# A change to a kernel

A Trainium2 kernel in raw Bass. Each change is traced through the code before it is run; then its result is given, and at the end why.

## The inputs

From the reference program:

~~~python
D_MODEL = 1024
BATCH = 1
SEQ = 512
DEPTH = 1
POOL_WIDTH = D_MODEL // 2
POOL_WINDOWS = (2, 4, 8, 16)
N_POOL_GROUPS = len(POOL_WINDOWS)
POOL_GROUP = POOL_WIDTH // N_POOL_GROUPS
HEAD_DIM = 64
N_HEADS = (D_MODEL // 2) // HEAD_DIM
N_KV = 2
HEADS_PER_KV = N_HEADS // N_KV
Q_WIDTH = N_HEADS * HEAD_DIM
KV_WIDTH = N_KV * HEAD_DIM
CMP_STRIDE = 16
CMP_BLOCK = 2 * CMP_STRIDE
CMP_HIDDEN = 4 * HEAD_DIM
SLC_BLOCK = 64
N_SELECT = 16
WINDOW = 512
Q_BLOCK = SLC_BLOCK
ALIBI_MAX = 8.0
MIX_SIZES = (POOL_WIDTH, Q_WIDTH, KV_WIDTH, KV_WIDTH, KV_WIDTH, KV_WIDTH, KV_WIDTH, KV_WIDTH, 3 * N_HEADS, 2 * D_MODEL)
MIX_IN = sum(MIX_SIZES)
V_SLOTS = (3, 5, 7)
D_FF = 2816
ALPHA = (2.0 * DEPTH) ** 0.25
BETA = (8.0 * DEPTH) ** -0.25
LN_EPS = 1e-5
NEG = -1e30
FORCE = 1e9
kernel_name = 'hybrid_pool_nsa_macaron_block'
~~~

The reference program's inputs, by name, type and shape:

~~~text
x: float32 [1, 512, 1024]
c: float32 [1, 1024]
ln_in_g: float32 [1024]
ln_in_b: float32 [1024]
w_ada: float32 [1, 1024, 9216]
b_ada: float32 [1, 9216]
ffn1_w_in: float32 [1, 1024, 5632]
ffn1_w_out: float32 [1, 2816, 1024]
ln1_g: float32 [1, 1024]
ln1_b: float32 [1, 1024]
w_mix_in: float32 [1, 1024, 3864]
pool_w: float32 [1, 4, 128, 128]
pool_scale: float32 [1, 512]
cmp_pos_k: float32 [1, 32, 64]
cmp_k_w1: float32 [1, 2048, 256]
cmp_k_w2: float32 [1, 256, 64]
cmp_pos_v: float32 [1, 32, 64]
cmp_v_w1: float32 [1, 2048, 256]
cmp_v_w2: float32 [1, 256, 64]
w_branch_a: float32 [1, 512, 1024]
w_branch_b: float32 [1, 512, 1024]
w_mix_out: float32 [1, 1024, 1024]
ln2_g: float32 [1, 1024]
ln2_b: float32 [1, 1024]
ffn2_w_in: float32 [1, 1024, 5632]
ffn2_w_out: float32 [1, 2816, 1024]
ln3_g: float32 [1, 1024]
ln3_b: float32 [1, 1024]
~~~

## The kernel

This version passes the check below. Parts that the changes do not touch are left out, as marked.

~~~python
import math
from contextlib import ExitStack
import numpy as np
import concourse.bass as bass
from concourse import mybir
F32 = mybir.dt.float32
F32R = mybir.dt.float32r
ALU = mybir.AluOpType
ACT = mybir.ActivationFunctionType
AX = mybir.AxisListType
P = 128
D = 1024
T = 512
KT = D // P
TT = T // P
F = 2816
FT = F // P
HEADS, HEAD = 8, 64
GROUPS = 2
HPG = HEADS // GROUPS
STRIDE = 16
N_CMP = T // STRIDE - 1
CROWS = 32 + N_CMP
CPAD = 32
HID_T = 2
PAIRS = 16
WINDOWS = (2, 4, 8, 16)
NEG = -1e30
EPS = 1e-5
ALPHA = 2.0 ** 0.25
GELU_A, GELU_B = math.sqrt(2.0 / math.pi), 0.044715
OUT_SPLIT = (8, 7, 7)
IN_PANELS = 2 * FT
OUT_PANELS = 3 * KT
MIX = ["kc", "vc", "u0", "u1", "u2", "u3", "gate", "q0", "q1", "q2", "q3", "kslc", "kwin",
       "vslc", "vwin", "poolw"]
MIX8 = [n for n in MIX if n != "poolw"]
B_FFN1 = 0
B_MIX = B_FFN1 + IN_PANELS + OUT_PANELS
B_BRANCH = B_MIX + len(MIX)
B_MIXOUT = B_BRANCH + 3 * KT
B_FFN2 = B_MIXOUT + KT
N_PANELS = B_FFN2 + IN_PANELS + OUT_PANELS
assert B_MIX % 4 == 0 and B_FFN2 % 4 == 0
C_BADA, C_LNG, C_LNB, C_PSCALE, C_C = 0, 72, 104, 136, 140
N_COLS = 148
LNS = 4
P_OFF = [0, 128, 384, 768]
P_LEN = 1280
PAIR_UNITS = [(j, br) for j in range(HPG) for br in range(2)]
NPU = len(PAIR_UNITS)
TURNS = [(0, (0, 1)), (1, (0, 1)), (2, (0,)), (2, (1,)), (3, (0,)), (3, (1,))]
TURN_BANK = [4, 5, 7]
PT_T = 3 * P
PT_LEN = 13 * P
O_BANK = 6
FIRST = 6
FIRST_LOADS = [("p", 0), ("a", 0), ("a", 1), ("a", 2), ("a", 3), ("p", 1), ("a", 4), ("a", 5), ("p", 2), ("a", 6),
               ("a", 7), ("p", 3), ("p", 4), ("p", 5), ("p", 6)]
FIRST_SPLITS = [[2], [3], [4], [5], [], [6], [], []]
AHEAD = 4
FIRST_BANK = [6, 7, 4, 5, 6, 7, 6, 7]
POOL_NORM = 5
LAST_ORDER = [0, 1, 5, 2, 3, 6, 4, 7]
SBUF_BASE = 16512
O_X = SBUF_BASE
O_HHI = O_X + 4 * KT * T
O_HLO = O_HHI + 4 * KT * T
O_RAW = O_HLO + 4 * KT * T
O_WHI = O_RAW + 2 * 4096
O_WLO = O_WHI + 4 * 4096
O_ADARAW = O_WLO + 4 * 4096
O_ACC = O_ADARAW + 3 * 2048
O_SCR = O_ACC + 3 * 4096
O_REGION = O_SCR + 4 * 2048
O_CONST = O_REGION + 2 * FT * 4 * T
def need(eng, sem, value):
    if not isinstance(value, int) or value > 0:
        eng.wait_ge(sem, value)
def build(nc, xT, cols, ada_w, ada1, ffn_in, ffn_out, mix_w, pool_w, branch_w, mixout_w,
          w1, w2, pos, ident_in, dist_in, cbias_in, cmask_in, icnt_in, out):
    with ExitStack() as ctx:
        def at(name, shape, offset, dt=F32):
            return nc.alloc_sbuf_tensor_at(name, shape, dt, offset=offset)
        ctx.enter_context(nc.sbuf_tensor("whole", [P, 53200], F32))
        X = at("X", [P, KT, T], O_X)
# ... lines 87 to 92 left out
        acc = at("acc", [P, 3, 1024], O_ACC)
        scr = at("scr", [P, 4, T], O_SCR)
        hbuf = at("hbuf", [P, KT, T], O_REGION + 20480)
        act_hi = at("act_hi", [P, FT, T], O_REGION, F32R)
        act_lo = at("act_lo", [P, FT, T], O_REGION + FT * 2048, F32R)
        ada_first = [at(f"ada_first{k}", [P, KT, 2 * P], O_REGION + (8192 * k if k < 2 else 20480 + 8192 * k))
                     for k in range(KT)]
        R = O_REGION
        cpad = at("cpad", [P, KT, 32], R + 86016)
        arow = at("arow", [P, KT, 2 * P], O_ACC)
        sqsum = at("sqsum", [P, T], R + 16384)
        pick = at("pick", [P, 2], R + 89088)
        first_b = at("first_b", [P, 8], R + 89600)
        qT = at("qT", [P, 4, T], R)
        kT = at("kT", [P, 2, T], R + 8192)
        V = at("V", [P, 2, TT, P], R + 12288)
        vT = at("vT", [P, 2, T], R + 16384)
        w1v = at("w1v", [P, PAIRS, 256], R)
        blocks = at("blocks", [P, 4, PAIRS // 2, 64], R + 20480)
        PT = at("PT", [P, 2, 2, PT_LEN], O_ADARAW)
        Pr = at("Pr", [P, 2, 2, P_LEN], R + 20480)
        pads = at("pads", [P, 4, 528], R + 30720)
        hidden = at("hidden", [P, 4, 64], R + 39168)
        cbias = at("cbias", [P, TT, HEADS, N_CMP], R + 40960)
        PcT = at("PcT", [P, GROUPS, T], R + 40960)
        dist = at("dist", [P, T], R + 45056)
        abias = [at("abias0", [P, 2, T], R + 47104), at("abias1", [P, 2, T], R + 16384)]
        Pc = at("Pc", [P, TT, HEADS, CPAD], R + 51200)
        cmask = at("cmask", [P, TT, CPAD], R + 55296)
        G = at("G", [P, TT, 24], R + 55808)
        nmax = at("nmax", [P, 64], R + 56192)
        psumv = at("psumv", [P, 64], R + 56448)
        pscl = at("pscl", [P, 64], R + 56704)
        cst = at("cst", [P, 3, 32], R + 56960)
        pool_hi = at("pool_hi", [P, 4, T], R + 57344, F32R)
        pool_lo = at("pool_lo", [P, 4, T], R + 65536, F32R)
        o_hi = at("o_hi", [P, 4, T], R + 73728, F32R)
        o_lo = at("o_lo", [P, 4, T], R + 81920, F32R)
        w1k = at("w1k", [P, PAIRS, 256], R + 73728)
        mixed_hi = at("mixed_hi", [P, KT, T], R, F32R)
        mixed_lo = at("mixed_lo", [P, KT, T], R + 16384, F32R)
        tab = at("tab", [P, 2, 2, T], R + 32768)
        o = O_CONST
        ident = at("ident", [P, P], o)
        ones = at("ones", [P, P], o + 512)
        VC = at("VC", [P, P], o + 1024)
# ... lines 139 to 141 left out
        cact = at("cact", [P, 8], o + 2624)
        posv = at("posv", [P, 2, PAIRS], o + 2688)
        w2s = at("w2s", [P, 2, HID_T, HEAD], o + 2816)
        icnt = at("icnt", [P, 4, 16], o + 3840)
# ... lines 146 to 149 left out
        psum = ctx.enter_context(nc.psum_tensor("psum", [P, 8, T], F32))
        def bank(n, w=T):
            return psum[:, n, 0:w]
        def sem(name):
            return ctx.enter_context(nc.semaphore(name))
# ... lines 155 to 222 left out
        cmp_act = sem("cmp_act")
# ... lines 224 to 254 left out
        ADA_BASE = {1: 0, "mix": 48, 2: 96}
        N_ADA = {1: 6, "mix": 6, 2: 2}
        ADA_CHUNK = {1: 2, "mix": 5, 2: 8}
        ADA_SLOT = {1: [0, 0, 0], "mix": [16, 16, 16], 2: [32, 32, 32]}
        def ada_slot_count(phase, step, q):
            per = 2 if N_ADA[phase] == 6 else 1
            return ADA_SLOT[phase][q % 3] + per * step + q // 3 + 1
        def in_base(n):
            return B_FFN1 if n == 1 else B_FFN2
        def chunk_base(n):
            return 0 if n == 1 else FT
        @block.sync
        def _(sp):
            def panel(p, src, width=1024, slot=None):
                need(sp, split_done, p - 1)
                sp.dma_start(raw[:, slot, 0:width], src).then_inc(raw_landed[slot], 16)
            def ada_unit(phase, step, q):
                u = ADA_BASE[phase] + N_ADA[phase] * step + q
                need(sp, ada_used, u - (2 if N_ADA[phase] == 6 else 1))
                col = (ADA_CHUNK[phase] + q // 2) * 1024 + (q % 2) * 512
                sp.dma_start(ada_raw[:, q % 3, :], ada_w[step, :, col:col + 512]).then_inc(
                    ada_landed[q % 3], 16)
            def feed_forward(n):
                base = in_base(n)
                def step(it, with_ada, with_panels=True):
                    for j in range(4):
                        c = 2 * it + 2 + j // 2
                        if with_panels:
                            panel(base + 4 * it + 4 + j, ffn_in[n - 1, c, j % 2, :, :], slot=j % 2)
                        if with_ada:
                            per = N_ADA[n]
                            for q in ([0, 1], [2], [3, 4], [5])[j]:
                                if q < per:
                                    ada_unit(n, it, q)
# ... lines 289 to 322 left out
            def branch_panel(i):
                m, j = divmod(i, 3)
                if m < KT:
                    src = branch_w[m, :, :] if j == 2 else mix_w[k8 + 2 * m + j, :, :]
                    panel(B_BRANCH + i, src, slot=(B_BRANCH + i) % 2)
# ... lines 328 to 344 left out
        def _(gp):
            gp.memset(ones[:, :], 1.0).then_inc(memset_done, 1)
            gp.memset(cpad[:, :, :], 0.0).then_inc(memset_done, 1)
            def split(p, slot):
                gp.wait_ge(split_hi, p + 1)
                gp.tensor_tensor(w_lo[:, slot, :], raw[:, slot % 2, :], w_hi[:, slot, :].bitcast(F32),
                                 ALU.subtract).then_inc(split_done, 1)
# ... lines 352 to 364 left out
            def alibi(j):
                if j >= 2:
                    gp.wait_ge(shifted, 16 * (j - 1))
                if j == 1:
                    gp.wait_ge(v_turned, 2)
                for hd in range(2):
                    gp.tensor_scalar(abias[j % 2][:, hd, :], dist[:, :], 2.0 ** -(HPG * hd + j + 1), None,
                                     ALU.mult).then_inc(bias_made, 1)
            def normalize(u):
                gp.wait_ge(scales_made, 2 * u + 1)
                for t in range(TT - 1):
                    for hd in range(2):
                        n = 8 * u + 2 * t + hd
                        pr = Pr[:, u % 2, hd, P_OFF[t]:P_OFF[t] + P * (t + 1)]
                        gp.tensor_scalar(pr, pr, pscl[:, n:n + 1], None, ALU.mult).then_inc(probs_pool, 1)
# ... lines 380 to 404 left out
            for m in range(POOL_NORM, KT):
                gp.wait_ge(rows_copied, 2 * 1 + 1)
                gp.tensor_tensor(X[:, m, :], X[:, m, :], scr[:, 2, :], ALU.mult).then_inc(pool_scaled, 1)
                gp.wait_ge(rows_copied, 2 * 1 + 2)
                gp.wait_ge(pool_scaled, m - POOL_NORM + 1)
                gp.tensor_tensor(X[:, m, :], X[:, m, :], scr[:, 3, :], ALU.subtract).then_inc(xhat_pool, 1)
        @block.tensor
        def _(pe):
            def product(o_, wslot, kk, xh, xl, first, last):
                ws = slice(kk * P, (kk + 1) * P)
                pe.matmul(o_, w_hi[:, wslot, ws], xh, start=first, stop=False)
                pe.matmul(o_, w_hi[:, wslot, ws], xl, start=False, stop=False)
                return pe.matmul(o_, w_lo[:, wslot, ws], xh, start=False, stop=last)
            def panel_over_h(p, wslot, b, h_wait=None):
                pe.wait_ge(split_done, p + 1)
                for k in range(KT):
                    if h_wait is not None:
                        pe.wait_ge(h_split, h_wait + k + 1)
                    ins = product(bank(b), wslot, k, h_hi[:, k, :], h_lo[:, k, :], k == 0, k == KT - 1)
                ins.then_inc(panels_used, 1)
            def turn_modulation(s, b, taken):
                need(pe, ada_taken, taken)
                for m in range(8):
                    ins = pe.transpose(psum[:, b + m // 4, (m % 4) * P:(m % 4) * P + P],
                                       acc[:, s, m * P:(m + 1) * P], ident[:, :])
                ins.then_inc(ada_cols, 1)
            def first_modulation_rows(k):
                b = FIRST_BANK[k]
                pe.wait_ge(ada0_landed[k], 16)
                if k == 0:
                    pe.wait_ge(cpad_made, 1)
                if k >= AHEAD:
                    pe.wait_ge(first_mod, k - AHEAD + 1 if k < 6 else k - 1)
                for r in range(KT):
                    q = r % 4
                    ins = pe.matmul(psum[32 * q:32 * q + 32, b, 0:2 * P], cpad[:, r, :],
                                    ada_first[k][:, r, :], start=(r < 4), stop=(r >= 4))
                ins.then_inc(first_rows, 1)
            def first_modulation_cols(k):
                b = FIRST_BANK[k]
                pe.wait_ge(first_rows_taken, k + 1)
                for i in range(2):
                    ins = pe.matmul(psum[:, b, 2 * P + 2 * i:2 * P + 2 * i + 2], arow[:, k, P * i:P * i + P],
                                    ones[:, 0:2], start=True, stop=True)
                ins.then_inc(first_cols, 1)
            def first_norm():
                for m in range(KT):
                    if m % 2 == 0:
                        pe.wait_ge(x_landed[m // 2], 16)
                    q = 32 * (m % 2)
                    pe.matmul(psum[q:q + 32, 0, :], ones[:, 0:32], X[:, m, :], start=(m < 2), stop=(m >= 6))
                    pe.wait_ge(x_squared if m % 2 else sq_done, m // 2 + 1)
                    ins = pe.matmul(psum[64 + q:96 + q, 0, :], ones[:, 0:32], hbuf[:, m, :],
                                    start=(m < 2), stop=(m >= 6))
                ins.then_inc(x_summed, 1)
            def first_norm_columns():
                pe.wait_ge(pick_made, 5)
                pe.wait_ge(x_sums_taken, 1)
                for t in range(TT):
                    ins = pe.matmul(psum[:, 1, 2 * t:2 * t + 2], sqsum[:, t * P:(t + 1) * P], pick[:, :],
                                    start=True, stop=True)
                ins.then_inc(x_stats, 1)
            def first_norm_row(i):
                pe.wait_ge(stats_small, i + 1)
                for t in range(TT):
                    ins = pe.matmul(psum[:, 2 + i, t * P:(t + 1) * P], st[:, (0, 5)[i], t:t + 1].broadcast_to([P, P]),
                                    ident[:, :], start=True, stop=True)
                ins.then_inc(rows_ready, 1)
            def norm_stats(L):
                for i, added in enumerate((s_added, q_added)):
                    pe.wait_ge(added, 7 * L)
                    for t in range(TT):
                        ins = pe.transpose(psum[:, 6 + i, t * P:(t + 1) * P],
                                           scr[:, i, t * P:(t + 1) * P], ident[:, :])
                    ins.then_inc(stats_ready, 1)
                for i in range(2):
                    pe.wait_ge(rows_made, 2 * L - 1 + i)
                    pe.matmul(bank(6 + i), ones[:, :], scr[:, i, :], start=True, stop=True).then_inc(rows_ready, 1)
            def feed_forward(n):
                base, cb = in_base(n), chunk_base(n)
                def chunk(it, c2, b, taken=None):
                    c = 2 * it + c2
                    need(pe, hidden_made, cb + c - 1 if taken is None else taken)
                    for gu in range(2):
                        panel_over_h(base + 2 * c + gu, 2 * c2 + gu, b + gu)
# ... lines 490 to 550 left out
                first_modulation_rows(k)
                first_modulation_cols(k)
            feed_forward(1)
            pidx = {name: B_MIX + i for i, name in enumerate(MIX)}
            def k8_panel(name, h_wait=None):
                n = MIX8.index(name)
                b = n % 2
                if n in (2, 3):
                    pe.wait_ge(kv_blocks, 4 * (n - 1))
                if n > 3:
                    pe.wait_ge(act_evac, n - 3)
                p = pidx[name]
                panel_over_h(p, p % 4, b, h_wait)
            k8_panel("kc", 8)
            for name in ("vc", "u0", "u1", "u2", "u3"):
                k8_panel(name)
            pe.wait_ge(mixc_landed, 16 * 5)
            pe.wait_ge(kv_blocks, 8)
            for kv in range(2):
                for i in range(PAIRS):
                    half = i // 8
                    ins = pe.matmul(psum[0:CROWS, 2, 256 * kv:256 * kv + 256],
                                    blocks[:, 2 * kv + half, i % 8, half:half + CROWS], (w1k, w1v)[kv][:, i, :],
                                    start=(i == 0), stop=(i == PAIRS - 1))
            ins.then_inc(cmp_hidden, 1)
            k8_panel("gate")
            pe.wait_ge(cmp_act, 1)
            for n in range(4):
                ins = pe.transpose(psum[:, 3, 64 * n:64 * n + CROWS], scr[0:CROWS, 0, P * n:P * n + P],
                                   ident[0:CROWS, 0:CROWS])
            ins.then_inc(cmp_turned, 1)
            k8_panel("q0")
            pe.wait_ge(cmp_hidden_T, 1)
            for g in range(GROUPS):
                for kt in range(HID_T):
                    pe.matmul(psum[64 * g:64 * g + 64, 2, 0:N_CMP], w2s[:, 0, kt, :],
                              hidden[:, kt, 32 * g:32 * g + N_CMP], start=(kt == 0), stop=(kt == 1))
            for g in range(GROUPS):
                for kt in range(HID_T):
                    ins = pe.matmul(psum[0:31, 2, 64 + 64 * g:128 + 64 * g],
                                    hidden[:, 2 + kt, 32 * g:32 * g + N_CMP], w2s[:, 1, kt, :],
                                    start=(kt == 0), stop=(kt == 1))
            ins.then_inc(cmp_kv, 1)
            pe.wait_ge(act_evac, MIX8.index("gate") - 1)
            for t in range(TT):
                ins = pe.transpose(psum[:, 4, P * t:P * t + P], vT[:, 0, t * P:(t + 1) * P], ident[:, :])
            ins.then_inc(gates_T, 1)
            for name in ("q1", "q2", "q3"):
                k8_panel(name)
            pe.wait_ge(cmp_kv_taken, 2)
            pe.wait_ge(act_evac, MIX8.index("q3") - 1)
            for t in range(TT):
                for j in range(HPG):
                    col = ((t % 2) * HPG + j) * 2 * N_CMP
                    ins = pe.matmul(psum[:, 6 + t // 2, col:col + 2 * N_CMP], qT[:, j, t * P:(t + 1) * P],
                                    kcB[:, :], start=True, stop=True)
                if t % 2:
                    ins.then_inc(cmp_scored, 1)
            k8_panel("kslc")
# ... lines 610 to 763 left out
        def _(act):
            chain = [0]
            def link(ins):
                chain[0] += 1
                ins.then_inc(act_chain, 1)
                act.wait_ge(act_chain, chain[0])
            def split(p, slot, filled):
                act.wait_ge(raw_landed[slot % 2], 16 * filled)
                need(act, panels_used, p - 3)
                act.activation(w_hi[:, slot, :], raw[:, slot % 2, :], ACT.Copy).then_inc(split_hi, 1)
            todo = [0]
            def split_before(used):
                while todo[0] < min(used + 3, N_PANELS):
                    p = todo[0]
                    split(p, p % 4, p // 2 + 1)
                    todo[0] += 1
            def wait_used(used):
                split_before(used)
                act.wait_ge(panels_used, used)
            def square(L, m):
                act.wait_ge(z_done, 8 * (L - 1) + m + 1)
                if m >= 2:
                    act.wait_ge(q_added, 7 * (L - 1) + max(m - 2, 1))
                act.activation(scr[:, 2 + m % 2, :], X[:, m, :], ACT.Square).then_inc(sq_done, 1)
            def first_row(k):
                act.wait_ge(first_rows, k + 1)
                act.activation(arow[:, k, :], psum[:, FIRST_BANK[k], 0:2 * P],
                               ACT.Copy).then_inc(first_rows_taken, 1)
            def norm(L):
# ... lines 793 to 798 left out
                if L == 3:
                    for i in range(2):
                        act.wait_ge(rows_ready, 2 * L + i + 1)
                        act.activation(scr[:, 2 + i, :], bank(6 + i), ACT.Copy).then_inc(rows_copied, 1)
                if L:
                    act.wait_ge(mod_ready, L + 1)
                if L < 3:
                    def make_h(m):
                        act.wait_ge(xhat_done, 8 * L + m + 1)
                        if L == 0:
                            act.wait_ge(first_mod, m + 1)
                        act.activation(hbuf[:, m, :], X[:, m, :], ACT.Identity,
                                       bias=mod[:, 1, m:m + 1], scale=mod[:, 0, m:m + 1]).then_inc(h_made, 1)
                    def make_hi(m):
                        act.wait_ge(h_made, 8 * L + m)
                        act.activation(h_hi[:, m, :], hbuf[:, m, :], ACT.Copy).then_inc(h_hi_done, 1)
                    if L == 0:
                        act.wait_ge(scaled, 1)
                        act.activation(scr[:, 2, :], bank(2), ACT.Copy).then_inc(rows_copied, 1)
                        act.wait_ge(xhat_done, 1)
                        act.wait_ge(first_mod, 1)
                        act.activation(h_hi[:, 0, :], X[:, 0, :], ACT.Identity,
                                       bias=mod[:, 1, 0:1], scale=mod[:, 0, 0:1]).then_inc(h_hi_done, 1)
                        act.activation(scr[:, 3, :], bank(3), ACT.Copy).then_inc(rows_copied, 1)
                        split(1, 1, 1)
                        todo[0] = 2
# ... lines 825 to 853 left out
            def feed_forward(n):
                base, cb = in_base(n), chunk_base(n)
                def chunk(it, c2, b=None):
                    c = 2 * it + c2
                    if not (isinstance(c, int) and c == 0):
                        act.wait_ge(hidden_made, cb + c)
                        act.activation(act_hi[:, c - 1, :] if isinstance(c, int) else
                                       act_hi[:, bass.ds(c - 1, 1), :].rearrange("p o t -> p (o t)"),
                                       scr[:, 1 - c2, :], ACT.Copy).then_inc(act_hi_done, 1)
                    if b is None:
                        split(base + 2 * c + 3, (2 * c2 + 3) % 4, base // 2 + c + 2)
# ... lines 865 to 885 left out
                act.wait_ge(hidden_made, cb + FT)
                act.activation(act_hi[:, FT - 1, :], scr[:, (FT - 1) % 2, :], ACT.Copy).then_inc(act_hi_done, 1)
            act.dma_start(colv[:, :], cols[:, :]).then_inc(cols_landed, 16)
            act.dma_start(ident[:, :], ident_in[:, :]).then_inc(const_landed, 16)
            act.dma_start(posv[:, :, :], pos[:, :, :]).then_inc(const_landed, 16)
            act.dma_start(w2s[:, :, :, :], w2[:, :, :, :]).then_inc(const_landed, 16)
            act.dma_start(icnt[:, :, :], icnt_in[:, :, :]).then_inc(const_landed, 16)
            act.wait_ge(cols_landed, 16)
# ... lines 894 to 905 left out
            act.wait_ge(panels_used, B_MIX)
            act.dma_start(w1k[:, :, :], w1[0, :, :, :]).then_inc(mixc_landed, 16)
            act.dma_start(w1v[:, :, :], w1[1, :, :, :]).then_inc(mixc_landed, 16)
            act.dma_start(cbias[:, :, :, :], cbias_in[:, :, :, :]).then_inc(mixc_landed, 16)
            act.dma_start(cmask[:, :, :], cmask_in[:, :, :]).then_inc(mixc_landed, 16)
            act.dma_start(dist[:, :], dist_in[:, :]).then_inc(mixc_landed, 16)
            norm(1)
            def taken(name):
                return B_MIX + MIX.index(name) + 1
            def k8_bank(name):
                return MIX8.index(name) % 2
            for g in range(4):
                wait_used(taken(f"u{g}"))
                if g == 0:
                    act.wait_ge(pool_delta, 1)
                if g >= 2:
                    act.wait_ge(pool_delta, g)
                act.activation(pads[:, g % 2, 16:528], bank(k8_bank(f"u{g}")), ACT.Copy).then_inc(act_evac, 1)
                if g >= 1:
                    act.wait_ge(pool_delta, g + 1)
                    act.activation(pool_hi[:, g - 1, :], pads[:, 2 + (g - 1) % 2, 16:528],
                                   ACT.Copy).then_inc(pool_hi_done, 1)
            act.wait_ge(pool_delta, 5)
            act.activation(pool_hi[:, 3, :], pads[:, 3, 16:528], ACT.Copy).then_inc(pool_hi_done, 1)
            act.wait_ge(cmp_hidden, 1)
            hb = psum[0:CROWS, 2, :]
            sq = scr[0:CROWS, 1, :]
            act.activation(sq, hb, ACT.Square).then_inc(cmp_sq, 1)
            act.wait_ge(cmp_arg, 1)
            act.activation(sq, sq, ACT.Tanh, scale=GELU_A).then_inc(cmp_tanh, 1)
            wait_used(taken("gate"))
            act.activation(vT[:, 0, :], bank(k8_bank("gate")), ACT.Tanh, scale=0.5).then_inc(act_evac, 1)
            wait_used(taken("q0"))
            act.activation(qT[:, 0, :], bank(k8_bank("q0")), ACT.Copy, scale=HEAD ** -0.5).then_inc(act_evac, 1)
            for j in range(1, 4):
                wait_used(taken(f"q{j}"))
                act.activation(qT[:, j, :], bank(k8_bank(f"q{j}")), ACT.Copy, scale=HEAD ** -0.5).then_inc(act_evac, 1)
            act.wait_ge(cmp_shifted, 1)
            act.activation(Pc[:, :, :, 0:N_CMP], Pc[:, :, :, 0:N_CMP], ACT.Exp).then_inc(cmp_exp, 1)
            for br, name in enumerate(("kslc", "kwin")):
                wait_used(taken(name))
                act.activation(kT[:, br, :], bank(k8_bank(name)), ACT.Copy).then_inc(act_evac, 1)
            def exps(u, t):
                for hd in range(2):
                    n = 8 * u + 2 * t + hd
                    act.wait_ge(shifted, n + 1)
                    pr = Pr[:, u % 2, hd, P_OFF[t]:P_OFF[t] + P * (t + 1)]
                    act.activation(pr, pr, ACT.Exp, bias=nmax[:, n:n + 1], scale=-1.0,
                                   accum_out=psumv[:, n:n + 1]).then_inc(exp_done, 1)
            def take_turned(u, i):
                if u >= 2:
                    act.wait_ge(o_made, u - 1)
                act.wait_ge(turned, 6 * u + i + 1)
                t, heads = TURNS[i]
                w = P * (t + 1)
                dst = PT[:, u % 2, heads[0]:heads[-1] + 1, PT_T * t:PT_T * t + w]
                src = bank(TURN_BANK[i % 3], w * len(heads)).rearrange("p (h c) -> p h c", c=w)
                act.activation(dst, src, ACT.Copy).then_inc(turned_act, 1)
            def take_heads(j):
                act.wait_ge(o_made, 2 * j + 2)
                act.activation(o_hi[:, j, :], bank(O_BANK), ACT.Copy).then_inc(o_hi_done, 1)
# ... lines 967 to 1013 left out
        def _(dve):
            chain = [0]
            def link(ins):
                chain[0] += 1
                ins.then_inc(dve_chain, 1)
                dve.wait_ge(dve_chain, chain[0])
            def sums(L, m):
                if m == 0:
                    return
                if m > 1:
                    dve.wait_ge(s_added, 7 * (L - 1) + m - 1)
                dve.wait_ge(z_done, 8 * (L - 1) + m + 1)
                a = X[:, 0, :] if m == 1 else scr[:, 0, :]
                dve.tensor_tensor(scr[:, 0, :], a, X[:, m, :], ALU.add).then_inc(s_added, 1)
            def squares(L, m):
                if m == 0:
                    return
                dve.wait_ge(sq_done, KT // 2 + 8 * (L - 1) + m + 1)
                if m > 1:
                    dve.wait_ge(q_added, 7 * (L - 1) + m - 1)
                a = scr[:, 2, :] if m == 1 else scr[:, 1, :]
                dve.tensor_tensor(scr[:, 1, :], a, scr[:, 2 + m % 2, :], ALU.add).then_inc(q_added, 1)
            def modulation(b, chunk):
                for i in range(2):
                    ins = dve.tensor_reduce(colp[:, 4 * i:4 * i + 4],
                                            bank(b + i).rearrange("p (m c) -> p m c", c=P), AX.X, ALU.add)
                link(ins)
                dve.tensor_tensor(ada[:, 8 * chunk:8 * chunk + 8], colp[:, 0:8],
                                  colv[:, C_BADA + 8 * chunk:C_BADA + 8 * chunk + 8],
                                  ALU.add).then_inc(ada_taken, 1)
            def norm_columns(L):
                g = colv[:, C_LNG + 8 * L:C_LNG + 8 * L + 8]
                b = colv[:, C_LNB + 8 * L:C_LNB + 8 * L + 8]
                if L < 3:
# ... lines 1048 to 1053 left out
                    dve.tensor_scalar(mod[:, 3, :], b, ALPHA, None, ALU.mult)
                    dve.tensor_tensor(mod[:, 1, :], mod[:, 1, :], sh, ALU.add).then_inc(mod_ready, 1)
                else:
                    dve.tensor_scalar(mod[:, 2, :], g, 1.0, None, ALU.mult)
                    dve.tensor_scalar(mod[:, 3, :], b, 1.0, None, ALU.mult).then_inc(mod_ready, 1)
            def norm(L):
# ... lines 1060 to 1066 left out
                else:
# ... lines 1068 to 1076 left out
                    link(dve.scalar_tensor_tensor(st[:, 3, :], st[:, 6, :], 1.0 / D, st[:, 2, :], ALU.mult, ALU.subtract))
                dve.tensor_scalar(st[:, 3, :], st[:, 3, :], 0.0, EPS, ALU.max, ALU.add).then_inc(var_done, 1)
                dve.wait_ge(std_done, L + 1)
                link(dve.reciprocal(st[:, 5, :], st[:, 4, :]))
# ... lines 1081 to 1111 left out
            def norm_tiles(L):
                for m in range((POOL_NORM if L == 3 else KT) + 1):
                    normalize_tile(L, m)
            def ada_unit(phase, step, q):
# ... lines 1116 to 1124 left out
                else:
                    dve.wait_ge(ada_used, u - N_ADA[phase] + 1)
                    dve.scalar_tensor_tensor(a, ada_raw[:, q % 3, :], sc, a, ALU.mult, ALU.add).then_inc(ada_used, 1)
            def feed_forward(n):
                base, cb = in_base(n), chunk_base(n)
                def lo(c, b):
                    dve.wait_ge(act_hi_done, cb + c + 1)
                    if isinstance(c, int):
                        hi, lo_ = act_hi[:, c, :], act_lo[:, c, :]
                    else:
                        hi = act_hi[:, bass.ds(c, 1), :].rearrange("p o t -> p (o t)")
                        lo_ = act_lo[:, bass.ds(c, 1), :].rearrange("p o t -> p (o t)")
                    dve.tensor_tensor(lo_, scr[:, b, :], hi.bitcast(F32), ALU.subtract).then_inc(act_split, 1)
                def chunk(it, c2, with_ada, b=None):
                    c = 2 * it + c2
# ... lines 1140 to 1143 left out
                    dve.scalar_tensor_tensor(scr[:, c2, :], scr[:, c2, :], 1.0, bank(b0),
                                             ALU.add, ALU.mult).then_inc(gated, 1)
                    per = N_ADA[n] // 2
                    units = range(per * c2, per * c2 + per) if with_ada else ()
# ... lines 1148 to 1151 left out
                    dve.wait_ge(panels_used, base + (FIRST if b is not None and b < FIRST else 2 * c + 2))
                    dve.tensor_tensor(scr[:, c2, :], scr[:, c2, :], bank(b0 + 1), ALU.mult).then_inc(hidden_made, 1)
                    if b is not None:
                        for q in units:
# ... lines 1156 to 1167 left out
            def residual(L, gate_chunk, factor, used):
# ... lines 1169 to 1171 left out
                for m in range(KT):
# ... lines 1173 to 1187 left out
                    dve.scalar_tensor_tensor(X[:, m, :], bank(y_bank + m % 2), mod[:, 4, m:m + 1], X[:, m, :],
                                             ALU.mult, ALU.add).then_inc(z_done, 1)
                    sums(L, m)
                squares(L, KT - 1)
# ... lines 1192 to 1209 left out
            def first_columns(k):
                dve.wait_ge(first_cols, k + 1)
                shift_, scale_ = psum[:, FIRST_BANK[k], 2 * P:2 * P + 1], psum[:, FIRST_BANK[k], 2 * P + 2:2 * P + 3]
                link(dve.scalar_tensor_tensor(mod[:, 5, k:k + 1], scale_, first_b[:, k:k + 1], b0[:, k:k + 1],
                                              ALU.add, ALU.mult))
                dve.scalar_tensor_tensor(mod[:, 0, k:k + 1], scale_, first_b[:, k:k + 1], g0[:, k:k + 1],
                                         ALU.add, ALU.mult)
                dve.scalar_tensor_tensor(mod[:, 1, k:k + 1], shift_, colv[:, C_BADA + k:C_BADA + k + 1],
                                         mod[:, 5, k:k + 1], ALU.add, ALU.add).then_inc(first_mod, 1)
            def first_low(k):
                dve.wait_ge(h_hi_done, k + 1)
                dve.tensor_tensor(h_lo[:, k, :], hbuf[:, k, :], h_hi[:, k, :].bitcast(F32),
                                  ALU.subtract).then_inc(h_split, 1)
            def first_tile(m):
                if m == 0:
                    dve.wait_ge(rows_ready, 1)
                else:
                    dve.wait_ge(rows_copied, 2)
                dve.tensor_tensor(X[:, m, :], X[:, m, :], scr[:, 2, :] if m else bank(2),
                                  ALU.subtract).then_inc(scaled, 1)
                if m == 0:
                    dve.wait_ge(rows_ready, 2)
                dve.wait_ge(scaled, m + 1)
                dve.tensor_tensor(X[:, m, :], X[:, m, :], scr[:, 3, :] if m else bank(3),
                                  ALU.mult).then_inc(xhat_done, 1)
            norm(0)
# ... lines 1236 to 1238 left out
            dve.wait_ge(first_mod, 1)
            link(dve.tensor_scalar(hbuf[:, 0, :], X[:, 0, :], mod[:, 0, 0:1], mod[:, 1, 0:1], ALU.mult, ALU.add))
            first_low(0)
            first_columns(1)
# ... lines 1243 to 1245 left out
            for m in range(1, KT):
                if m + 1 < KT:
                    first_tile(m + 1)
                first_low(m)
                if m - 1 + AHEAD < KT:
                    first_columns(m - 1 + AHEAD)
            feed_forward(1)
            ob1 = B_FFN1 + IN_PANELS
            residual(1, 2, 0.25, lambda m: ob1 + 3 * m + 3)
            norm(1)
            norm_tiles(1)
            def taken(name):
                return B_MIX + MIX.index(name) + 1
            dve.wait_ge(h_split, 16)
            for i in range(4):
                ins = dve.memset(pads[:, i, 0:16], 0.0)
            ins.then_inc(pool_delta, 1)
            dve.memset(Pc[:, :, :, N_CMP:CPAD], 0.0)
            for kv, name in enumerate(("kc", "vc")):
                dve.wait_ge(panels_used, taken(name))
                for half in range(2):
                    for r in range(2):
                        for g in range(GROUPS):
                            src = psum[64 * g:64 * g + 64, kv, r:T:2].rearrange("p (n i) -> p i n", i=8)
                            dst = blocks[64 * r:64 * r + 64, 2 * kv + half, :, 32 * g:32 * g + 32]
                            pp = posv[64 * r:64 * r + 64, kv:kv + 1, 8 * half:8 * half + 8]\
                                .rearrange("p o i -> p i o").broadcast_to([64, 8, 32])
                            ins = dve.tensor_tensor(dst, src, pp, ALU.add)
                            if r == 1:
                                ins.then_inc(kv_blocks, 1)
            for g, w in enumerate(WINDOWS):
                dve.wait_ge(act_evac, g + 1)
                u = pads[:, g % 2, :]
                s = pads[:, 2 + g % 2, :]
                if g >= 2:
                    dve.wait_ge(pool_split, g - 1)
                link(dve.tensor_tensor(s[:, 1:528], u[:, 1:528], u[:, 0:527], ALU.add))
                step = 2
                cur, oth = s, scr[:, 2:4, :].rearrange("p a t -> p (a t)")
                while step < w:
                    lo_ = 2 * step - 1
                    link(dve.tensor_tensor(oth[:, lo_:528], cur[:, lo_:528], cur[:, lo_ - step:528 - step], ALU.add))
                    cur, oth = oth, cur
                    step *= 2
                head = cst[:, g % 2, 0:16]
                link(dve.tensor_tensor(head, cur[:, 16:32], icnt[:, g, :], ALU.mult))
                link(dve.scalar_tensor_tensor(s[:, 16:528], cur[:, 16:528], 1.0 / w, u[:, 16:528],
                                              ALU.mult, ALU.subtract))
                dve.tensor_tensor(s[:, 16:32], head, u[:, 16:32], ALU.subtract).then_inc(pool_delta, 1)
                if g >= 1:
                    dve.wait_ge(pool_hi_done, g)
                    dve.tensor_tensor(pool_lo[:, g - 1, :], pads[:, 2 + (g - 1) % 2, 16:528],
                                      pool_hi[:, g - 1, :].bitcast(F32), ALU.subtract).then_inc(pool_split, 1)
            dve.wait_ge(pool_hi_done, 4)
            dve.tensor_tensor(pool_lo[:, 3, :], pads[:, 3, 16:528],
                              pool_hi[:, 3, :].bitcast(F32), ALU.subtract).then_inc(pool_split, 1)
            hb = psum[0:CROWS, 2, :]
            sq = scr[0:CROWS, 1, :]
            dve.wait_ge(cmp_sq, 1)
            link(dve.tensor_scalar(sq, sq, GELU_B, 1.0, ALU.mult, ALU.add))
            dve.tensor_tensor(sq, sq, hb, ALU.mult).then_inc(cmp_arg, 1)
            dve.memset(kcB[:, :], 0.0)
            dve.wait_ge(cmp_tanh, 1)
            dve.scalar_tensor_tensor(scr[0:CROWS, 0, :], sq, 1.0, hb, ALU.add, ALU.mult).then_inc(cmp_act, 1)
            dve.wait_ge(cmp_turned, 1)
            dve.tensor_copy(hidden[:, :, 0:CROWS], psum[:, 3, 0:256].rearrange("p (n c) -> p n c", c=64)[:, :, 0:CROWS])\
               .then_inc(cmp_hidden_T, 1)
            dve.wait_ge(cmp_kv, 1)
            for g in range(GROUPS):
                rows = slice(64 * g, 64 * g + 64)
                ins = dve.tensor_scalar(kcB[rows, N_CMP * g:N_CMP * g + N_CMP], psum[rows, 2, 0:N_CMP], 0.5, None, ALU.mult)
            ins.then_inc(cmp_kv_taken, 1)
            for r in range(4):
                ins = dve.tensor_scalar(VC[32 * r:32 * r + 31, :], psum[0:31, 2, 64:192], 0.5, None, ALU.mult)
            ins.then_inc(cmp_kv_taken, 1)
            dve.wait_ge(gates_T, 1)
            gt = psum[:, 4, :].rearrange("p (t c) -> p t c", c=P)[:, :, 0:24]
            dve.tensor_scalar(G[:, :, :], gt, 0.5, 0.5, ALU.mult, ALU.add).then_inc(gates_taken, 1)
            Pv = Pc[:, :, :, 0:N_CMP]
            dve.wait_ge(mixc_landed, 16 * 5)
            for t in range(TT):
                dve.wait_ge(cmp_scored, t // 2 + 1)
                col = (t % 2) * HEADS * N_CMP
                src = psum[:, 6 + t // 2, col:col + HEADS * N_CMP].rearrange("p (j g n) -> p g j n", g=2, n=N_CMP)
                last = dve.tensor_tensor(Pc[:, t, :, 0:N_CMP].rearrange("p (g j) n -> p g j n", g=2), src,
                                         cbias[:, t, :, :].rearrange("p (g j) n -> p g j n", g=2), ALU.add)
            link(last)
            link(dve.tensor_reduce(cst[:, 0, :], Pv, AX.X, ALU.max))
            def over_blocks(v, t):
                return v[:, 8 * t:8 * t + 8].rearrange("p (h o) -> p h o", o=1).broadcast_to([P, 8, N_CMP])
            for t in range(TT):
                ins = dve.tensor_tensor(Pc[:, t, :, 0:N_CMP], Pc[:, t, :, 0:N_CMP], over_blocks(cst[:, 0, :], t), ALU.subtract)
            ins.then_inc(cmp_shifted, 1)
            dve.wait_ge(cmp_exp, 1)
            link(dve.tensor_reduce(cst[:, 1, :], Pv, AX.X, ALU.add))
            link(dve.reciprocal(cst[:, 1, :], cst[:, 1, :]))
            dve.wait_ge(gates_taken, 1)
# ... lines 1343 to 1380 left out
            def take_turned(u, i):
                if u >= 2:
                    dve.wait_ge(o_made, u - 1)
                dve.wait_ge(turned, 6 * u + i + 1)
                t, heads = TURNS[i]
                w = P * (t + 1)
                dst = PT[:, u % 2, heads[0]:heads[-1] + 1, PT_T * t:PT_T * t + w]
                src = bank(TURN_BANK[i % 3], w * len(heads)).rearrange("p (h c) -> p h c", c=w)
                dve.tensor_copy(dst, src).then_inc(turned_dve, 1)
            def take_heads(j):
                dve.wait_ge(o_hi_done, j + 1)
                dve.tensor_tensor(o_lo[:, j, :], bank(O_BANK), o_hi[:, j, :].bitcast(F32),
                                  ALU.subtract).then_inc(o_split, 1)
# ... lines 1394 to 1426 left out
            def mixed_lo_part(m):
                dve.wait_ge(br_hi, m + 1)
                dve.tensor_tensor(mixed_lo[:, m, :], tab[:, m % 2, 0, :], mixed_hi[:, m, :].bitcast(F32),
                                  ALU.subtract).then_inc(br_split, 1)
            for m in range(KT):
# ... lines 1432 to 1435 left out
                for q in range(2):
                    dve.wait_ge(br_tanh, 2 * m + q + 1)
                    dve.scalar_tensor_tensor(tab[:, m % 2, q, :], tab[:, m % 2, q, :], 1.0, bank(b + 2 + q),
                                             ALU.add, ALU.mult).then_inc(br_gated, 1)
                dve.wait_ge(br_gated, 2 * m + 2)
                dve.tensor_tensor(tab[:, m % 2, 0, :], tab[:, m % 2, 0, :], tab[:, m % 2, 1, :],
                                  ALU.add).then_inc(br_mixed, 1)
                mixed_lo_part(m)
            residual(2, 5, 0.5, lambda m: B_MIXOUT + m + 1)
# ... lines 1445 to 1451 left out
def _tiles(w):
    K, N = w.shape
    return np.ascontiguousarray(w.reshape(K // P, P, N // P, P).transpose(2, 1, 0, 3)).reshape(N // P, P, K)
# ... lines 1455 to 1473 left out
    at = {f"u{g}": np.arange(P) + P * g for g in range(4)}
# ... lines 1475 to 1477 left out
        at[n] = np.arange(P) + kv0 + P * i
# ... lines 1479 to 1483 left out
def kernel(**inputs):
# ... lines 1485 to 1487 left out
    def column(v):
        return v.reshape(-1, P).T
# ... lines 1490 to 1497 left out
    def ffn_in(w):
        panels = np.stack([_tiles(w[:, :F]), _tiles(w[:, F:])], axis=1).reshape(2 * FT, P, KT, P)
        first = panels[:FIRST].transpose(2, 0, 1, 3).reshape(FIRST, KT, P, P).transpose(0, 2, 1, 3)
        return np.concatenate([first, panels[FIRST:]]).reshape(FT, 2, P, D)
# ... lines 1502 to 1517 left out
    ins = {}
    for name in arrays:
        arrays[name] = np.ascontiguousarray(arrays[name])
        ins[name] = nc.dram_tensor(f"in_{name}", arrays[name].shape, F32, kind="ExternalInput").ap()
    out = nc.dram_tensor("out_0", (KT, P, T), F32, kind="ExternalOutput").ap()
# ... lines 1523 to 1528 left out
~~~

## The check

Each version is built for the chip and then run in the instruction-level simulator with its race detector on. The run must end, and the outputs must be finite and agree with the reference within bounds. A version can fail by a data race, a semaphore race, a deadlock, NaN or inf, wrong values, a read of memory that it has not written, or a refusal by the build. The simulator fills memory that was never written with NaN and refuses most reads of bytes that still belong to an earlier tile.

## Change 1, to the kernel above

~~~diff
--- before.py
+++ after.py
@@ -20,7 +20,6 @@
 HPG = HEADS // GROUPS
 STRIDE = 16
 N_CMP = T // STRIDE - 1
-CROWS = 32 + N_CMP
 CPAD = 32
 HID_T = 2
 PAIRS = 16
@@ -109,6 +108,7 @@
         vT = at("vT", [P, 2, T], R + 16384)
         w1v = at("w1v", [P, PAIRS, 256], R)
         blocks = at("blocks", [P, 4, PAIRS // 2, 64], R + 20480)
+        blocks_flat = at("blocks_flat", [P, 4 * 512 + 1], R + 20480)
         PT = at("PT", [P, 2, 2, PT_LEN], O_ADARAW)
         Pr = at("Pr", [P, 2, 2, P_LEN], R + 20480)
         pads = at("pads", [P, 4, 528], R + 30720)
@@ -566,29 +566,28 @@
                 k8_panel(name)
             pe.wait_ge(mixc_landed, 16 * 5)
             pe.wait_ge(kv_blocks, 8)
-            for kv in range(2):
-                for i in range(PAIRS):
-                    half = i // 8
-                    ins = pe.matmul(psum[0:CROWS, 2, 256 * kv:256 * kv + 256],
-                                    blocks[:, 2 * kv + half, i % 8, half:half + CROWS], (w1k, w1v)[kv][:, i, :],
-                                    start=(i == 0), stop=(i == PAIRS - 1))
+            for i in range(PAIRS):
+                half = i // 8
+                for kv in range(2):
+                    first = 512 * (2 * kv + half) + 64 * (i % 8) + half
+                    ins = pe.matmul(psum[64 * kv:64 * kv + 64, 2, 0:256], blocks_flat[:, first:first + 64],
+                                    (w1k, w1v)[kv][:, i, :], start=(i == 0), stop=(i == PAIRS - 1))
             ins.then_inc(cmp_hidden, 1)
             k8_panel("gate")
             pe.wait_ge(cmp_act, 1)
-            for n in range(4):
-                ins = pe.transpose(psum[:, 3, 64 * n:64 * n + CROWS], scr[0:CROWS, 0, P * n:P * n + P],
-                                   ident[0:CROWS, 0:CROWS])
+            for kt in range(HID_T):
+                ins = pe.transpose(psum[:, 3, P * kt:P * kt + P], scr[:, 0, P * kt:P * kt + P], ident[:, :])
             ins.then_inc(cmp_turned, 1)
             k8_panel("q0")
             pe.wait_ge(cmp_hidden_T, 1)
             for g in range(GROUPS):
                 for kt in range(HID_T):
                     pe.matmul(psum[64 * g:64 * g + 64, 2, 0:N_CMP], w2s[:, 0, kt, :],
-                              hidden[:, kt, 32 * g:32 * g + N_CMP], start=(kt == 0), stop=(kt == 1))
+                              hidden[:, 2 * kt, 32 * g:32 * g + N_CMP], start=(kt == 0), stop=(kt == 1))
             for g in range(GROUPS):
                 for kt in range(HID_T):
                     ins = pe.matmul(psum[0:31, 2, 64 + 64 * g:128 + 64 * g],
-                                    hidden[:, 2 + kt, 32 * g:32 * g + N_CMP], w2s[:, 1, kt, :],
+                                    hidden[:, 2 * kt + 1, 32 * g:32 * g + N_CMP], w2s[:, 1, kt, :],
                                     start=(kt == 0), stop=(kt == 1))
             ins.then_inc(cmp_kv, 1)
             pe.wait_ge(act_evac, MIX8.index("gate") - 1)
@@ -928,8 +927,8 @@
             act.wait_ge(pool_delta, 5)
             act.activation(pool_hi[:, 3, :], pads[:, 3, 16:528], ACT.Copy).then_inc(pool_hi_done, 1)
             act.wait_ge(cmp_hidden, 1)
-            hb = psum[0:CROWS, 2, :]
-            sq = scr[0:CROWS, 1, :]
+            hb = psum[:, 2, 0:256]
+            sq = scr[:, 1, 0:256]
             act.activation(sq, hb, ACT.Square).then_inc(cmp_sq, 1)
             act.wait_ge(cmp_arg, 1)
             act.activation(sq, sq, ACT.Tanh, scale=GELU_A).then_inc(cmp_tanh, 1)
@@ -1261,6 +1260,7 @@
                 ins = dve.memset(pads[:, i, 0:16], 0.0)
             ins.then_inc(pool_delta, 1)
             dve.memset(Pc[:, :, :, N_CMP:CPAD], 0.0)
+            dve.memset(blocks_flat[:, 4 * 512:], 0.0)
             for kv, name in enumerate(("kc", "vc")):
                 dve.wait_ge(panels_used, taken(name))
                 for half in range(2):
@@ -1299,16 +1299,16 @@
             dve.wait_ge(pool_hi_done, 4)
             dve.tensor_tensor(pool_lo[:, 3, :], pads[:, 3, 16:528],
                               pool_hi[:, 3, :].bitcast(F32), ALU.subtract).then_inc(pool_split, 1)
-            hb = psum[0:CROWS, 2, :]
-            sq = scr[0:CROWS, 1, :]
+            hb = psum[:, 2, 0:256]
+            sq = scr[:, 1, 0:256]
             dve.wait_ge(cmp_sq, 1)
             link(dve.tensor_scalar(sq, sq, GELU_B, 1.0, ALU.mult, ALU.add))
             dve.tensor_tensor(sq, sq, hb, ALU.mult).then_inc(cmp_arg, 1)
             dve.memset(kcB[:, :], 0.0)
             dve.wait_ge(cmp_tanh, 1)
-            dve.scalar_tensor_tensor(scr[0:CROWS, 0, :], sq, 1.0, hb, ALU.add, ALU.mult).then_inc(cmp_act, 1)
+            dve.scalar_tensor_tensor(scr[:, 0, 0:256], sq, 1.0, hb, ALU.add, ALU.mult).then_inc(cmp_act, 1)
             dve.wait_ge(cmp_turned, 1)
-            dve.tensor_copy(hidden[:, :, 0:CROWS], psum[:, 3, 0:256].rearrange("p (n c) -> p n c", c=64)[:, :, 0:CROWS])\
+            dve.tensor_copy(hidden[:, :, :].rearrange("p n c -> p (n c)"), psum[:, 3, 0:256])\
                .then_inc(cmp_hidden_T, 1)
             dve.wait_ge(cmp_kv, 1)
             for g in range(GROUPS):
~~~

### Trace

**Step 1. The hunks.**
- Constants: `CROWS` (63) is removed.
- Allocation: new `blocks_flat`, [128, 2049] fp32 at R+20480, over `blocks`.
- PE hidden product: the loop becomes i outer, kv inner; the output becomes `psum[64*kv:64*kv+64, 2, 0:256]`; the stationary operand is 64 columns of `blocks_flat`.
- PE transposes: two of 128x128 into bank 3 replace four of 63 rows.
- PE second layer: `hidden` index becomes `2*kt` for K and `2*kt+1` for V.
- ACT: `hb` and `sq` become 128 partitions by 256 columns.
- DVE: a memset of word 2048 of `blocks_flat`; `hb`, `sq`, the gated product and the copy to `hidden` are reshaped.
- No semaphore, increment or wait changes.

**Step 2. Does the removed name survive?** The printed uses of `CROWS` were the PE, ACT and DVE lines that the diff replaces. No remaining printed line names it. The left-out lines are stated to be untouched, and none is guessed at.

**Step 3. Which bytes does `blocks_flat` add?** `blocks` holds 4*8*64 = 2048 words, 8192 bytes, ending at R+28672. The new name reaches R+28676. `pads` starts at R+30720, so it is clear. `hbuf` (R+20480 to R+36864) and `Pr` (R+20480 to R+40960) overlap the extra word: offset 8192 is `hbuf[:, 4, 0]`, and in `Pr` it is word 2048, the set u=0, hd=1, position 768.

**Step 4. Can the memset hit a live `hbuf[:, 4, 0]`?** The DVE passes `dve.wait_ge(h_split, 16)` before the pad memsets and this one. Sixteen counts is all eight tiles of norms 0 and 1, and tile 4's low part is formed only after its `h_hi` copy has read `hbuf`. Eight tiles per norm leave no tile 4 pending, so the word is free. `Pr` is filled from scores that the PE makes later in its own order, after the hidden product.

**Step 5. Does the PE see the memset finished?** It has no increment. Later DVE operations on the same strict FIFO queue carry `kv_blocks`: per kv, two halves by two g with r == 1, hence 4, total 8. The Trainium skill's VectorE page says the next operation starts only when the pipe is empty, except that one that is not held starts earlier, with a warning that a directly following dependent read on the engine may be stale. Here the reader is the PE, behind `pe.wait_ge(kv_blocks, 8)`, and eight or more block additions separate them. The memset's neighbours write `Pc` and `blocks`, disjoint bytes.

**Step 6. Indices of the stationary operand.** `first = 512*(2*kv+half) + 64*(i%8) + half`.
- i=0, kv=0: 0 to 63, `blocks[:, 0, 0, 0:64]`.
- i=7, kv=1: 1024+448 = 1472 to 1535.
- i=8, kv=0: 513 to 576; the last word is row 1, column 0 of the next pair.
- i=15, kv=0: 961 to 1024; word 1024 belongs to kv=1, covered by the wait for 8.
- i=15, kv=1: 1985 to 2048; word 2048 is the zeroed one, and the bound 2049 holds.

Words 0 to 2047 are written: `dst` takes columns 0:32 and 32:64 for both partition halves and all eight i. Output rows 0 to 62 equal the earlier 63 rows; row 63 is extra and finite.

**Step 7. Do the two interleaved groups clear each other?** kv=0 starts, then kv=1 starts while kv=0 is open, in the same bank 2. The Trainium skill's PSUM page gives the zero region as the bank times the quadrants written. kv=0 writes partitions 0 to 63 (quadrants 0, 1), kv=1 writes 64 to 127 (quadrants 2, 3). Each group gets start at i=0 and stop at i=15. Independent sums follow.

**Step 8. Legality.** K=128 partitions from partition 0, M=64, N=256 fp32, 1024 bytes in one bank; output starts at partitions 0 and 64. Both operands are fp32. The row span is the whole array for both, so no two row tiles write one bank. The increment sits on i=15, kv=1; matmuls complete in program order, so it covers kv=0 as well.

**Step 9. Is bank 2's upper half free, and does it stay unread by others?** The k8 panels use banks 0 and 1. ACT squares after `cmp_hidden`; DVE reads `hb` after `cmp_sq`, with ACT's tanh reading only `scr`; the second DVE read follows `cmp_tanh`. The PE meanwhile does only the gate panel in bank 0, then waits for `cmp_act`. The second layer writes bank 2 after `cmp_hidden_T`, behind both DVE reads. No bank collision arises.

**Step 10. `scr` rows 63 to 127.** Slots 0 and 1 were last read whole by the norm's `ones` matmuls, earlier in PE order than `cmp_hidden`. Pooling uses slots 2 and 3 only. Square writes all 128 by 256 of slot 1, `tensor_scalar` and Tanh rewrite the same extent, and the gated product writes slot 0, columns 0:256. Each DVE operation has at most one PSUM tensor input.

**Step 11. Transposes and index order.** Transpose kt turns `scr[:, 0, 128*kt:128*kt+128]` so that bank 3 column 128*kt + 64*kv + row holds hidden unit 128*kt + p. Both transposes fill 256 columns. The flat copy puts that at `hidden[:, 2*kt+kv, row]`: kt=0 gives slots 0 (K), 1 (V); kt=1 gives 2 and 3. The readers use `2*kt` with `w2s[:, 0, kt]` and `2*kt+1` with `w2s[:, 1, kt]`, which match.

**Step 12. Does the extra row leak?** The readers take columns `32*g:32*g+31`, that is 0 to 30 and 32 to 62. Column 31 was already a cross-group value and unread; column 63 is unread. During transposition every input is finite, so row 63 brings no NaN. `hidden` ends at R+40192, below `cbias` at R+40960.

**Step 13. Weights' lifetime.** Both `w1k` and `w1v` are now read until i=15. `qT`, over `w1v`, is written only after `wait_used(taken("q0"))`, a panel the PE runs later; `vT` lies outside it. `o_hi`, over `w1k`, follows the attention products. These hold with the new order.

**Step 14. Weighing.** No printed line yields a fault. The riskiest new access is the one-word overrun at i=15, kv=1, closed by `dve.memset(blocks_flat[:, 4 * 512:], 0.0)` together with `pe.wait_ge(kv_blocks, 8)`. The interleaved groups in bank 2 come next, closed by their disjoint quadrants. The forecast is a pass.

Verdict before the run: it passes the check (chance of passing: 93 in 100).

### Result

The version read memory that it had not written, or went out of bounds.

~~~text
RuntimeError: Attempt to read data for sbuf tensor blocks_flat_80 (id: 38) accessed memory that's potentially conflicting with
  - blocks_79 (line 83, 
~~~

## Trying a fix

The message names a read through `blocks_flat_80` (id 38) that conflicts with `blocks_79`; line 83 stands in the `blocks_79` entry, which is cut there. Change 1 added an allocation, `blocks_flat`, over `blocks` at R+20480. The DVE additions write words 0 to 2047 through `blocks`, and `blocks_flat` writes only word 2048. The PE, after `kv_blocks` reaches 8, reads `blocks_flat[:, first:first + 64]`, first at i=0, kv=0: words 0 to 63, still owned by `blocks`. Semaphores order the accesses but do not change the owner. Writer and reader need one allocation. Keeping `blocks_flat` and making `blocks` a four-dimensional view of its first 4*8*64 = 2048 words serves every `dst` line; enlarging `blocks` instead would not keep its shape. The other printed reshaped accesses, to `scr` and `hidden`, use one allocation each.

~~~diff
--- before.py
+++ after.py
@@ -108,6 +108,6 @@
         vT = at("vT", [P, 2, T], R + 16384)
         w1v = at("w1v", [P, PAIRS, 256], R)
-        blocks = at("blocks", [P, 4, PAIRS // 2, 64], R + 20480)
         blocks_flat = at("blocks_flat", [P, 4 * 512 + 1], R + 20480)
+        blocks = blocks_flat[:, 0:4 * 512].rearrange("p (a i c) -> p a i c", i=PAIRS // 2, c=64)
         PT = at("PT", [P, 2, 2, PT_LEN], O_ADARAW)
         Pr = at("Pr", [P, 2, 2, P_LEN], R + 20480)
~~~

The block additions, the memset and the matmul reads now all name `blocks_flat`, so the 2049 words have one owner, and the view gives the same addresses: strides 512, 64 and 1. The new risk is slicing a rearranged view with partitions, an integer and a range, though similar views are sliced elsewhere. The interleaved groups in bank 2 and the new transposes were not reached before and could hide a second fault, but their quadrants and indices agree. A pass is likely. Chance of passing: 89 in 100.

The patched version passed the check.

The run confirms that one owner for the 2049 words satisfies the check, and that the rearranged view can be indexed and sliced. It also passed the interleaved groups and new transposes, none of them tested alone; the patched version was not run on a chip. The patch only quiets the check: addresses, values, instructions and waits stay the same. It gives up no overlap or part of the change. The view could instead be formed at the `dst` line.

## Why change 1 failed

The stated check ties bytes to the tensor they belong to, not only to their address, and refuses most reads of bytes that still belong to another allocation. Before the change the DVE additions and the PE's stationary operand both used `blocks`, so they met that rule. It is a rule of the check. A chip sees addresses only, and every word read is written before `pe.wait_ge(kv_blocks, 8)` passes, so by the code only the checker objects.

The trace in hindsight. Step 6's "Words 0 to 2047 are written" holds for the addresses but stops short: it took a write to the same address as enough and never asked through which allocation those bytes were written. Step 3 met the overlap, yet asked only about the extra word against `pads`, `hbuf` and `Pr`. Step 14's "No printed line yields a fault" is false for that reason, and so its forecast of a pass was wrong. It then ranked the one-word overrun as the riskiest access, though that word is the only one written under the name it is read by.

The diff and the printed kernel showed this: the diff adds another `at(...)` at R + 20480, changes the matmul operand, and leaves the `dst` line on `blocks`.

Step 3 is also incomplete: `act_hi` (R to R + 45056) and `mixed_lo` (R + 16384 to R + 32768) lie over the extra word too. Step 13 is incomplete: `w1v` fills R to R + 16384, so it lies under `kT` and `V` as well as `qT`, and `w1k` under `o_lo` as well as `o_hi`. The index, quadrant and layout counts hold, and the patched version passed with them unchanged.

To carry over. When a change adds a second tensor over the bytes of an existing one, check for each read through the new tensor that the last write of those bytes went through the same allocation; a view of that allocation counts as the same. Equal addresses and a correct wait do not satisfy this checker.
